# A change to a kernel

A Trainium2 kernel in Tile for eight cores. Each change is traced through the code before it is run; then its result is given, and at the end why.

## The inputs

From the reference program:

~~~python
D_MODEL = 1024
BATCH = 1
SEQ = 512
DEPTH = 1
GRID_W = 64
CTX_LEN = 256
F32 = jnp.float32
NORM_EPS = 1e-6
HG_HEADS = 4
HG_HEAD_DIM = 128
HG_WIDTH = HG_HEADS * HG_HEAD_DIM
HG_CHUNK = 32
HG_EXP_CLIP = 30.0
AT_HEADS = 8
AT_KV_HEADS = 2
AT_HEAD_DIM = 64
AT_GROUP = AT_HEADS // AT_KV_HEADS
AT_Q_BLOCK = 128
ROPE_THETA = 10000.0
HY_WIDTH = 512
HY_EMB_DIM = 33
HY_BANDS = (HY_EMB_DIM - 1) // 2
HY_FILTER_WIDTH = 64
HY_INNER = 2
HY_FAST_DECAY = 0.3
HY_SLOW_DECAY = 1.5
HY_TARGET = 1e-2
D_FF = 2816
SPLIT_SIZES = (HG_WIDTH, HG_WIDTH, HG_WIDTH, HG_WIDTH, HG_WIDTH,
               AT_HEADS * AT_HEAD_DIM, AT_KV_HEADS * AT_HEAD_DIM, AT_KV_HEADS * AT_HEAD_DIM,
               3 * HY_WIDTH, 3 * D_MODEL)
D_IN = sum(SPLIT_SIZES)
SPLIT_POINTS = tuple(sum(SPLIT_SIZES[:i + 1]) for i in range(len(SPLIT_SIZES) - 1))
kernel_name = "hybrid_dit_hgrn2_gqa_hyena_ctxprefix"
~~~

The reference program's inputs, by name, type and shape, before any split over the cores:

~~~text
x: bfloat16 [1, 512, 1024]
c: bfloat16 [1, 1024]
ctx: bfloat16 [1, 256, 1024]
c_ctx: bfloat16 [1024]
w_ada: bfloat16 [1, 1024, 6144]
b_ada: bfloat16 [1, 6144]
g_pre_mix: bfloat16 [1, 1024]
g_post_mix: bfloat16 [1, 1024]
g_pre_ffn: bfloat16 [1, 1024]
g_post_ffn: bfloat16 [1, 1024]
w_in: bfloat16 [1, 1024, 7936]
hg_lower_bounds: bfloat16 [1, 2, 512]
hg_norm: bfloat16 [1, 128]
q_norm: bfloat16 [1, 64]
k_norm: bfloat16 [1, 64]
hy_conv_w: bfloat16 [1, 3, 1536]
hy_conv_b: bfloat16 [1, 1536]
hy_w1: bfloat16 [1, 33, 64]
hy_b1: bfloat16 [1, 64]
hy_wi: bfloat16 [1, 2, 64, 64]
hy_bi: bfloat16 [1, 2, 64]
hy_freq: bfloat16 [1, 64]
hy_w_last: bfloat16 [1, 64, 1024]
hy_bias: bfloat16 [1, 512]
w_oa: bfloat16 [1, 512, 1024]
w_ob: bfloat16 [1, 512, 1024]
w_oc: bfloat16 [1, 512, 1024]
w_out: bfloat16 [1, 1024, 1024]
w_up: bfloat16 [1, 1024, 5632]
ffn_conv_w: bfloat16 [1, 3, 5632]
ffn_conv_b: bfloat16 [1, 5632]
w_down: bfloat16 [1, 2816, 1024]
~~~

## The kernel

This version passes the check below. Parts that the changes do not touch are left out, as marked.

~~~python
import math
import ml_dtypes
import numpy as np
import concourse.bass as bass
from concourse import mybir
F32 = mybir.dt.float32
BF = mybir.dt.bfloat16
U8 = mybir.dt.uint8
AF = mybir.ActivationFunctionType
OP = mybir.AluOpType
GROUPS = [list(range(8))]
EPS = 1e-6
L = 512
ds = bass.ds
def input_shard_spec():
    c8 = ("core_a", "core_b", "hbm")
    return {
        "w_oa": (None, None, c8),
        "w_ob": (None, None, c8),
        "w_oc": (None, None, c8),
        "w_down": (None, c8, None),
    }
def _tables():
# ... lines 24 to 41 left out
    dft = np.stack([np.cos(ang), np.sin(ang)], axis=1)
# ... lines 43 to 45 left out
    col = np.tile(np.arange(64), rows).astype(np.float32)
# ... lines 47 to 89 left out
def kernel(tc, ins, outs, dbg=None):
    nc = tc.nc
    T = {k: nc.inline_tensor(v, name="tab_" + k) for k, v in _tables().items()}
# ... lines 93 to 101 left out
    ):
        def S(name, shape, dt=BF):
            return sb.tile(list(shape), dt, name=name)
        def temps(tag, bufs):
            return lambda name, shape, dt=BF: wk.tile(list(shape), dt, name=name, tag=tag, bufs=bufs)
        VH, VT, VY = temps("th", 4), temps("ta", 5), temps("ty", 4)
        def banks(tag, bufs):
            return lambda shape, dt=F32: psp.tile(list(shape), dt, name=tag, tag=tag, bufs=bufs)
        PA, PS, PC = banks("pa", 2), banks("ps", 2), banks("pc", 2)
        PB = lambda shape, dt=F32: PS([128, 1024], F32)
        def gather(dst, src_, stream, whole=None):
            with tc.collective(
                replica_groups=GROUPS, shared_outs=[dst if whole is None else whole], sems=1, stream=stream
            ) as cc:
                n = cc.remote_dma_broadcast_einops(dst, src_, remote_sem=cc.sems[0], repeat="R p f -> S p R f")
                cc.wait_inc(cc.sems[0], n, acquire=[dst if whole is None else whole])
        def dump(name, ap):
            if dbg is not None:
                dbg(nc, name, ap)
        ident = S("ident", [128, 128])
        VA = S("VA", [16, 128])
        VB = S("VB", [10, 128])
        VB2 = S("VB2", [28, 128])
        vh = S("vh", [128, 28], F32)
        VC = S("VC", [4, 64])
        VC2 = S("VC2", [17, 64])
        VD = S("VD", [8, 384])
# ... lines 129 to 135 left out
        wxv = S("wxv", [128, 8, 128])
# ... lines 137 to 143 left out
        cf = S("cf", [128, 12 + 128], F32)
        wl = S("wl", [64, 2, 64])
        decay = S("decay", [128, 4, 64], F32)
        cb = S("cb", [128, 512 + 1024])
        dft = S("dft", [128, 4, 2, L])
# ... lines 149 to 161 left out
        def load(out_, in_, lag=2):
            d = sp.dma_start(out=out_, in_=in_)
            if len(big) >= lag:
                tc.add_manual_dep(
                    d.ins,
                    big[-lag].ins.name,
                    mybir.DependencyInfo(mybir.DependencyClass.Sync, mybir.DependencyReason.DATA),
                    reason="few loads in flight",
                )
            big.append(d)
# ... lines 172 to 187 left out
        def win(out_, col, n):
            load(out_, w_in[:, :, ds(col, n)])
# ... lines 190 to 208 left out
        sp.dma_start(
            out=wl[:],
            in_=ins["hy_w_last"][0].rearrange("a (g c) -> a g c", g=2)[:, :, ds(pid * 64, 64)],
        )
        sp.dma_start(out=decay[:], in_=T["decay"][:, :, ds(pid * 64, 64)])
        win(w5[:, :, 3, :], hh * 128 + 2048, 128)
        win(wv[:, :, 0:128], hh * 128 + 1536, 128)
# ... lines 216 to 220 left out
        for q in range(2):
            load(dft[:, 2 * q : 2 * q + 2], T["dft"][:, 2 * q : 2 * q + 2, :, :])
        win(wxv[:, :, 0:64], pid * 64 + 3840, 64)
        win(wxv[:, :, 64:128], pid * 64 + 4352, 64)
        for g in range(3):
            win(wg[:, :, g, :], pid * 128 + 4864 + 1024 * g, 128)
# ... lines 227 to 250 left out
        dve.memset(epst[:], EPS)
        PSc = S("PSc", [128, 4, 257], F32)
        pe_ = PSc[:].rearrange("p (a b) c -> p a b c", b=2)
        dve.memset(pe_[:, :, 0, 256:257], 1.0)
        dve.memset(pe_[:, :, 1, 0:1], 1.0)
        zero1 = S("zero1", [128, 1], F32)
        dve.memset(zero1[:], 0.0)
        perm = cb[:, 0:512].rearrange("p (a b) -> p a b", a=4)
        sel = cb[:, 512:1536].rearrange("p (j g b) -> p j g b", j=2, g=4)
        quarter = S("quarter", [128, 4, 128])
        pool.memset(quarter[:], 0.0)
        for g in range(4):
            pool.memset(quarter[:, g, 32 * g : 32 * g + 32], 1.0)
        gate = [None]
        inphase = []
        def order(inst, after):
            tc.add_manual_dep(
                inst.ins,
                after.ins.name,
                mybir.DependencyInfo(mybir.DependencyClass.NoSync, mybir.DependencyReason.DATA),
                reason="table",
            )
        def phase(setname):
            g = act.preload_act_table_set(setname)
            for i_ in inphase:
                order(g, i_)
            inphase.clear()
            inphase.append(g)
            gate[0] = g
        def ACT(*a, **k):
            r = act.activation(*a, **k)
            if gate[0] is not None:
                order(r, gate[0])
            inphase.append(r)
            return r
        def sigmoids(f, k, z):
            n_ = z.shape[-1]
            t_ = wk.tile([128, 2, 256], F32, name="tnh", tag="ty", bufs=4)
            tv_ = t_[:] if len(z.shape) == 3 else t_[:, 0, :]
            ACT(tv_, z, AF.Tanh, scale=0.5)
            dve.tensor_scalar(f, tv_, 0.5, 0.5, OP.mult, OP.add)
            act.activation(k, tv_, AF.Identity, bias=half[:], scale=-0.5)
        def rstd_from(out_ap, in_ap, n):
            ACT(out_ap, in_ap, AF.Ln, bias=epst[0 : out_ap.shape[0], :], scale=1.0 / n)
            ACT(out_ap, out_ap, AF.Exp, scale=-0.5)
        gate[0] = g0
        inphase.append(g0)
        with tc.high_priority():
# ... lines 299 to 301 left out
            dve.tensor_tensor_reduce(
                sq[0:96, 512:1024], xo[:, 512:1024], xo[:, 512:1024], 1.0, 0.0, OP.mult, OP.add, ssq[:, 1:2]
            )
            rs = S("rs", [96, 1], F32)
            nv = S("nv", [96, 1], F32)
            drs = S("drs", [96, 96])
            dve.tensor_tensor(nv[:], ssq[:, 0:1], ssq[:, 1:2], OP.add)
            rstd_from(rs[:], nv[:], 1024)
            phase("silu_and_others")
            drsi = dve.tensor_scalar(drs[:], ident[0:96, 0:96], rs[:], None, OP.mult)
            xt = S("xt", [128, 2, 4, 96])
            xa = x[:].rearrange("p a c -> p (a c)").rearrange("p (g r k t) -> p g r k t", g=2, r=8, k=4)
            for g in range(2):
                b = PA([128, 4, 96])
                for k in range(4):
                    c0 = g * 512 + k * 128
                    pe.matmul(b[:, k, :], xo[:, c0 : c0 + 128], drs[:], start=True, stop=True)
                if g == 0:
                    dve.tensor_copy(xt[:, g], b[:])
                else:
                    act.copy(xt[:, g], b[:])
            def xgather(g):
                gather(xa[:, g].rearrange("p r k t -> p r (k t)"), xt[:, g].rearrange("p k t -> p (k t)"), "x%d" % g, xa[:, g])
            xgather(0)
        with tc.high_priority():
            bk = PA([128, 16], BF)
            pe.transpose(bk[:], VA[:], ident[0:16, 0:16])
            src = S("src", [128, 8, 2])
            ACT(src[:].rearrange("p k s -> p s k"), bk[:].rearrange("p (s k) -> p s k", s=2), AF.Silu)
            bk = PA([128, 10], BF)
            pe.transpose(bk[:], VB[:, :], ident[0:10, 0:10])
            vb = S("vb", [128, 10], F32)
            dve.tensor_copy(vb[:], bk[:])
# ... lines 335 to 341 left out
            modi = dve.tensor_tensor(
                mod[:],
                b[:].rearrange("p (j s) -> p j s", s=2),
                vb[:, 8:10].unsqueeze(2).to_broadcast([128, 2, 2]),
                OP.add,
            )
            mall = S("mall", [128, 16, 2], F32)
            gather(mall[:].rearrange("p (r j) s -> p r (j s)", r=8), mod[:].rearrange("p j s -> p (j s)"), "ada", mall[:])
        modp = S("modp", [128, 4], F32)
        pi = pool.tensor_copy(modp[:], mod[:].rearrange("p j s -> p (j s)"))
        with tc.high_priority(), tc.issue_after(pi.ins):
            xgather(1)
        gs1 = S("gs1", [128, 8, 2], F32)
        with tc.high_priority():
            dve.scalar_tensor_tensor(
                gs1[:], mall[:, 8:16, :], 1.0, vb[:, 0:8].unsqueeze(2).to_broadcast([128, 8, 2]), OP.add, OP.mult
            )
            hx = S("hx", [128, 8, 768])
            for k in range(8):
                xk = xa[:, k // 4, :, k % 4, :]
                lastd = dve.tensor_scalar(
                    hx[:, k, 0:512].rearrange("p (r t) -> p r t", r=8),
                    xk[:, :, 0:64],
                    gs1[:, k, 0:1],
                    mall[:, k, 0:1],
                    OP.mult,
                    OP.add,
                )
                xc_ = hx[:, k, 512:768].rearrange("p (r t) -> p r t", r=8)
                if k % 2:
                    act.activation(xc_, xk[:, :, 64:96], AF.Identity, bias=mall[:, k, 1:2], scale=gs1[:, k, 1:2])
                else:
                    pool.tensor_scalar(xc_, xk[:, :, 64:96], gs1[:, k, 1:2], mall[:, k, 1:2], OP.mult, OP.add)
        dump("hx", hx[:])
        def proj(out_ap, lhs, rhs):
            for k in range(8):
                pe.matmul(out_ap, lhs(k), rhs(k), start=k == 0, stop=k == 7)
        own = lambda k: hx[:, k, ds(th * 256, 256)]
        oth = lambda k: hx[:, k, ds(256 - th * 256, 256)]
        ctxr = lambda k: hx[:, k, 512:768]
        allx = lambda k: hx[:, k, 0:512]
        bk = PC([128, 4], BF)
        order(pe.transpose(bk[0:64, 0:4], VC[:, :], ident[0:4, 0:4]), lastm)
        vc = S("vc", [64, 4], F32)
        order(dve.tensor_copy(vc[:], bk[0:64, 0:4]), modi)
        frs = S("frs", [64, 1], F32)
        dve.tensor_scalar(frs[:], vc[:, 3:4], 1.0 / (2 * math.pi), None, OP.mult)
        order(dve.tensor_copy(hw1[:], hw1b[:]), modi)
        order(dve.tensor_copy(hwi[:], hwib[:]), modi)
        MAGIC = 12582912.0
        hall = S("hall", [64, 8, 64])
        curs = [zT[:]]
        def fstep(j):
            cur = curs[0]
            b = PC([64, 64])
            pe.matmul(b[:], hw1[:] if j == 0 else hwi[:, j - 1, :], cur, start=True, stop=True)
            y = wk.tile([64, 64], F32, name="fy", tag="fy", bufs=2)
            yi = dve.tensor_scalar(y[:], b[:], vc[:, j : j + 1], frs[:], OP.add, OP.mult)
            kf = wk.tile([64, 64], F32, name="fk", tag="fk", bufs=1)
            dve.tensor_scalar(kf[:], y[:], MAGIC, MAGIC, OP.add, OP.subtract)
            dve.tensor_tensor(y[:], y[:], kf[:], OP.subtract)
            h_ = S("fh%d" % j, [64, 64], F32 if j < 2 else BF)
            ACT(h_[:], y[:], AF.Sin, scale=2 * math.pi * (1 - 1e-6))
            curs[0] = h_[:]
            if j == 2:
                gather(hall[:], curs[0], "filt")
        for j in range(3):
            fstep(j)
# ... lines 410 to 412 left out
        def alt(tile_ap, m, lo, hi, slot_stride=256):
            base = tile_ap[:, 0, lo:hi]
            return bass.AP(
                base.tensor, base.offset, [list(base.ap[0]), [2 * m, (hi - lo) // (2 * m)], [slot_stride + m, 2], [1, m]]
            )
        b = PA([128, 2, 256])
        for g in range(2):
            proj(b[:, g, :], lambda k: w5[:, k, 1 + g, :], own)
        sigmoids(Tf[:], Kt[:], b[:])
        b = PC([128, 2, 256])
        for g in range(2):
            proj(b[:, g, :], lambda k: w5[:, k, 1 + g, :], ctxr)
        fc = VH("fc", [128, 2, 256], F32)
        kc = VH("kc", [128, 2, 256], F32)
        sigmoids(fc[:], kc[:], b[:])
        bq = PA([128, 256])
        proj(bq[:], lambda k: w5[:, k, 0, :], own)
        q0 = S("q0", [128, 256])
        dve.tensor_copy(q0[:], bq[:])
        dve.tensor_tensor(Qt[:, 0, :], bq[:], Tf[:, 1, :], OP.mult)
        dve.tensor_tensor(Qt[:, 1, :], bq[:], Tf[:, 0, :], OP.mult)
        K0 = S("K0", [128, 256])
        dve.tensor_tensor(K0[:], Kt[:, 0, :], Kt[:, 1, :], OP.add)
        AT = S("AT", [128, 6, 256])
        atdiag = bass.AP(AT[:].tensor, AT[:].offset, [list(AT[:].ap[0]), [384, 2], [1, 128]])
        b = PA([128, 2, 128])
        for c in range(2):
            pe.matmul(b[:, c, :], K0[:, c * 128 : c * 128 + 128], q0[:, c * 128 : c * 128 + 128], start=True, stop=True)
        dve.tensor_copy(atdiag, b[:])
        Tms = [Tf]
        def level(l):
            Tm = Tms[0]
            m = 1 << l
            nb = 256 // m
            if l < 7:
                b = PA([128, 2, 128])
                for c in range(2):
                    for e in range(2):
                        pe.matmul(
                            b[:, c, :].rearrange("p (a e m) -> p a e m", e=2, m=m)[:, :, e, :],
                            Kt[:, 1 - e, c * 128 : c * 128 + 128],
                            Qt[:, e, c * 128 : c * 128 + 128].rearrange("p (a e m) -> p a e m", e=2, m=m)[:, :, e, :],
                            start=True,
                            stop=True,
                        )
            else:
                b = PA([128, 2, 128])
                pe.matmul(b[:, 0, :], Kt[:, 0, 0:128], Qt[:, 1, 128:256], start=True, stop=True)
                pe.matmul(b[:, 1, :], Kt[:, 1, 128:256], Qt[:, 0, 0:128], start=True, stop=True)
            kv = alt(Kt[:], m, 0, 256)
            qv = alt(Qt[:], m, 0, 256)
            t0 = Tm[:, 0, 0:1]
            pstep = list(t0.ap[0])
            kt_in = bass.AP(t0.tensor, t0.offset + 1, [pstep, [2, nb // 2], [nb - 1, 2], [0, m]])
            qt_in = bass.AP(t0.tensor, t0.offset + nb + 1, [pstep, [2, nb // 2], [-nb - 1, 2], [0, m]])
            dve.tensor_tensor(qv, qv, qt_in, OP.mult)
            if l < 7:
                pool.tensor_tensor(kv, kv, kt_in, OP.mult)
                dve.copy_predicated(
                    atdiag, mask[:, l, :].unsqueeze(1).to_broadcast([128, 2, 128]), b[:]
                )
                Tn = S("T%d" % (l + 1), [128, 2, nb // 2], F32)
                tv = Tm[:].rearrange("p s (a e) -> p s a e", e=2)
                dve.tensor_tensor(Tn[:], tv[:, :, :, 0], tv[:, :, :, 1], OP.mult)
                Tms[0] = Tn
            else:
                act.copy(AT[:, 0, 128:256], b[:, 0, :])
                act.copy(AT[:, 1, 0:128], b[:, 1, :])
        level(0)
        b = PC([128, 256])
        proj(b[:], lambda k: w5[:, k, ds(2 - th, 1), :].rearrange("p a c -> p (a c)"), oth)
        fo = VH("fo", [128, 256], F32)
        ko = VH("ko", [128, 256], F32)
# ... lines 486 to 502 left out
        for i, n in enumerate((128, 128, 96)):
            load(wdn[0:n, i, :], ins["w_down"][0, i * 128 : i * 128 + n, :])
        t1 = PS([128, 2, 512])
        t2 = PS([128, 2, 512])
        bqa, bkx = t1[:, 0, 0:256], t1[:, 1, :]
        bkc = t2[0:64, 0, 0:256]
        bk = PC([128, 20], BF)
        bt = PC([128, 5])
        for hf_ in range(2):
            hp = slice(hf_ * 64, hf_ * 64 + 64)
            pe.transpose(bk[hp, 0:15], VC2[0:15, :], ident[0:15, 0:15])
            pe.matmul(bt[hp, 0:4], VC2[:, :], ident[0:17, 1 + hf_ : 11 + hf_ : 3], start=True, stop=True)
            pe.matmul(bt[hp, 4:5], VC2[:, :], ident[0:17, 15 + hf_ : 16 + hf_], start=True, stop=True)
        v2 = S("v2", [128, 15], F32)
        wx0 = S("wx0", [128, 5], F32)
        act.copy(v2[:], bk[:, 0:15])
        act.copy(wx0[:], bt[:])
        hyd, qn, kn = (v2[:, i : i + 1] for i in (12, 13, 14))
# ... lines 521 to 550 left out
        for s in range(2):
            dve.tensor_tensor(kzr[:, s, :], kz[:, 0:512], ropek[:, s, :], OP.mult)
        level(3)
        vall = S("vall", [128, 6, 192])
        def vt(i2):
            b = PC([128, 2, 192])
            for i in range(2):
                t0 = (i2 * 2 + i) * 128
                for k in range(8):
                    pe.matmul(b[:, i, :], hx[:, k, t0 : t0 + 128], wv[:, k, :], start=k == 0, stop=k == 7)
            act.copy(vall[:, 2 * i2 : 2 * i2 + 2, :], b[:])
        vt(0)
        level(4)
        bsq = t2[:, 1, 0:256]
        pe.matmul(bsq, bones[:], sqq[:], start=True, stop=True)
        t3 = PS([128, 1024])
        pe.matmul(t3[:, 0:512], ones[0:64, :], sqk[:, 0:512], start=True, stop=True)
        pe.matmul(t3[:, 512:768], ones[0:64, :], sqk[:, 512:768], start=True, stop=True)
        rq = VT("rq", [128, 256], F32)
        rk = S("rk", [128, 768], F32)
        rstd_from(rq[:], bsq, 64)
        rstd_from(rk[:], t3[:, 0:768], 64)
        vt(1)
        level(5)
        t4 = PS([128, 2, 512])
        for s in range(2):
            pe.matmul(t4[:, 0, 0:256], perm[:, s, :], qzr[:, s, :], start=s == 0, stop=s == 1)
        qrT = S("qrT", [128, 256])
        dve.tensor_tensor(qrT[:], t4[:, 0, 0:256], rq[:], OP.mult)
        krT = S("krT", [128, 768])
        t5 = PS([128, 1024])
        for s in range(2):
            pe.matmul(t5[:, 0:512], perm[0:64, 2 + s, :], kzr[:, s, :], start=s == 0, stop=s == 1)
        pe.matmul(t5[:, 512:768], perm[0:64, 2, :], kz[:, 512:768], start=True, stop=True)
        dve.tensor_tensor(krT[:], t5[:, 0:768], rk[:], OP.mult)
        vt(2)
        vtok = vall[:, :, 0:128]
        zb = zero1[:].to_broadcast([128, 256])
        def scan_suffix(slot, f):
            dve.tensor_tensor_scan(PSc[:, slot, 0:256][:, ::-1], f[:, ::-1], zb, 1.0, OP.mult, OP.add)
        def scan_prefix(slot, f):
            dve.tensor_tensor_scan(PSc[:, slot, 1:257], f, zb, 1.0, OP.mult, OP.add)
        scan_suffix(0, fc[:, 0, :])
        scan_prefix(1, fc[:, 1, :])
        scan_suffix(2, fo[:])
        scan_prefix(3, fo[:])
        Kc = S("Kc", [128, 2, 256])
        Ko = S("Ko", [128, 2, 256])
        pool.tensor_tensor(Kc[:, 0, :], kc[:, 0, :], PSc[:, 0, 1:257], OP.mult)
        pool.tensor_tensor(Kc[:, 1, :], kc[:, 1, :], PSc[:, 1, 0:256], OP.mult)
        pool.tensor_tensor(Ko[:, 0, :], ko[:], PSc[:, 2, 1:257], OP.mult)
        pool.tensor_tensor(Ko[:, 1, :], ko[:], PSc[:, 3, 0:256], OP.mult)
        cq = S("cq", [128, 2], F32)
        dve.scalar_tensor_tensor(
            cq[:], tht[:, ::-1], PSc[:, 2, 0:1], tht[:], OP.mult, OP.add
        )
        level(6)
        b = PC([128, 4, 128])
        for i in range(4):
            pe.matmul(b[:, i, :], hall[:, 2 * i : 2 * i + 2, :].rearrange("a r t -> a (r t)"), wl[:].rearrange("a g c -> a (g c)"), start=True, stop=True)
        hf = VY("hf", [128, 4, 2, 64], F32)
        for g in range(2):
            dve.tensor_tensor(hf[:, :, g, :], b[:, :, g * 64 : g * 64 + 64], decay[:], OP.mult)
        hsd = S("hsd", [128, 4, 2, 64])
        dve.tensor_tensor(hsd[:, :, 0, :], hf[:, :, 0, :], hf[:, :, 1, :], OP.add)
        dve.tensor_tensor(hsd[:, :, 1, :], hf[:, :, 0, :], hf[:, :, 1, :], OP.subtract)
        kr_ = S("kfr", [128, 4, 64], F32)
        ki_ = S("kfi", [128, 2, 4, 64], F32)
        level(7)
        mneg = S("mneg", [128, 4], F32)
        psm = S("psm", [128, 4], F32)
        PT = S("PT", [128, 4, 6, 128])
        pbf = [VT("pbf", [128, 768]) for t in range(4)]
        bm = S("bm", [128, 256])
        stiles = {}
        def score(t):
            i, j = t // 2, t % 2
            hp = slice(64 * j, 64 * j + 64)
            st = PS([128, 1024])
            lhs = qrT[hp, i * 128 : i * 128 + 128]
            pe.matmul(st[:, 0:512], lhs, krT[hp, 0:512], start=True, stop=True)
            pe.matmul(st[:, 512:768], lhs, krT[hp, 512:768], start=True, stop=True)
            stiles[t] = st
        def soft(t):
            st = stiles[t]
            dve.reduce_max(mneg[:, t : t + 1], st[:, 0:768], axis=mybir.AxisListType.X, negate=True)
            ACT(pbf[t][:], st[:, 0:768], AF.Exp, bias=mneg[:, t : t + 1], accum_out=psm[:, t : t + 1])
            dve.reciprocal(psm[:, t : t + 1], psm[:, t : t + 1])
        def ptr(t):
            i, j = t // 2, t % 2
            b = PA([128, 6, 128], BF)
            for c in range(6):
                pe.transpose(b[:, c, :], pbf[t][:, c * 128 : c * 128 + 128], ident[:])
            if t % 2:
                act.copy(PT[:, t], b[:])
            else:
                dve.tensor_copy(PT[:, t], b[:])
        pvs = {}
        def pv(t):
            b = PA([128, 64])
            for c in range(6):
                pe.matmul(b[:], PT[:, t, c, :], vall[:, c, 128:192], start=c == 0, stop=c == 5)
            ob = wk.tile([128, 64], BF, name="ob", tag="ob", bufs=4)
            dve.tensor_scalar(ob[:], b[:], psm[:, t : t + 1], None, OP.mult)
            pvs[t] = ob
        gz = S("gz", [128, 3, 512])
        gt = gz
        def gate_z(g):
            b = PC([128, 512])
            proj(b[:], lambda k: wg[:, k, g, :], allx)
            act.copy(gz[:, g, :], b[:])
        dgx = S("dgx", [128, 3, 128])
        dg0 = S("dg0", [128, 3, 64])
        for t_ in range(3):
            dve.tensor_scalar(dgx[:, t_, :], ident[:], wx0[:, t_ : t_ + 1], None, OP.mult)
            dve.tensor_scalar(dg0[h2_, t_, :], ident[h2_, 64:128], v2[h2_, 3 * t_ : 3 * t_ + 1], None, OP.mult)
        zx = S("zx", [128, 514])
        dve.memset(zx[:, 0:514:513], 0.0)
        score(0)
        score(1)
        Qc = S("Qc", [128, 2, 256])
        for s in range(2):
            dve.tensor_scalar(Qc[:, s, :], Qt[:, s, :], cq[:, s : s + 1], None, OP.mult)
        b = PA([128, 2, 256])
        for c in range(2):
            pe.matmul(
                b[:, c, :],
                Ko[:, ds(1 - th, 1), c * 128 : c * 128 + 128].rearrange("p a c -> p (a c)"),
                Qt[:, ds(th, 1), :].rearrange("p a c -> p (a c)"),
                start=True,
                stop=True,
            )
        act.copy(AT[:, 2:4, :], b[:])
        b = PA([128, 2, 256])
        for c in range(2):
            pe.matmul(b[:, c, :], Kc[:, 0, c * 128 : c * 128 + 128], Qc[:, 1, :], start=True, stop=False)
            pe.matmul(b[:, c, :], Kc[:, 1, c * 128 : c * 128 + 128], Qc[:, 0, :], start=False, stop=True)
        dve.tensor_copy(AT[:, 4:6, :], b[:])
        dump("AT", AT[:])
        bxv = PC([128, 512])
        proj(bxv[:], lambda k: wxv[:, k, :], allx)
        act.copy(zx[:, 1:513], bxv[:])
        soft(0)
        def kd(ft):
            b = PC([128, 2, 128])
            for cs in range(2):
                for i in range(4):
                    pe.matmul(
                        b[:, cs, :],
                        dft[:, i, cs, ft * 128 : ft * 128 + 128],
                        hsd[:, i, :, :].rearrange("p g c -> p (g c)"),
                        start=i == 0,
                        stop=i == 3,
                    )
            t1 = wk.tile([128, 2, 64], F32, name="kt", tag="kt", bufs=2)
            act.activation(t1[:, 0, :], b[:, 1, 0:64], AF.Copy, scale=cf[:, 4 + ft : 5 + ft])
            act.activation(t1[:, 1, :], b[:, 1, 64:128], AF.Copy, scale=cf[:, 8 + ft : 9 + ft])
            dve.scalar_tensor_tensor(
                kr_[:, ft, :], b[:, 0, 0:64], cf[:, ft : ft + 1], t1[:, 0, :], OP.mult, OP.add
            )
            dve.scalar_tensor_tensor(
                ki_[:, 0, ft, :], b[:, 0, 64:128], cf[:, 4 + ft : 5 + ft], t1[:, 1, :], OP.mult, OP.add
            )
        bo = PA([128, 256])
        for n_, c in enumerate((0, 1, 2, 3, 4, 5)):
            if c < 2:
                lhs = vtok[:, ds(th * 2 + c, 1), :].rearrange("p a c -> p (a c)")
            elif c < 4:
                lhs = vtok[:, ds(2 - th * 2 + (c - 2), 1), :].rearrange("p a c -> p (a c)")
            else:
                lhs = vtok[:, c, :]
            pe.matmul(bo[:], lhs, AT[:, c, :], start=n_ == 0, stop=n_ == 5)
        sqo = VH("sqo", [128, 256])
        act.activation(sqo[:], bo[:], AF.Square)
        b = PA([128, 256])
        pe.matmul(b[:], ones[:], sqo[:], start=True, stop=True)
        rso = VH("rso", [128, 256], F32)
        rstd_from(rso[:], b[:], 128)
        og = VH("og", [128, 256], F32)
        dve.scalar_tensor_tensor(og[:], bo[:], wx0[:, 4:5], zs[:], OP.mult, OP.mult)
        am = S("am", [128, 256])
        dve.tensor_tensor(am[:], og[:], rso[:], OP.mult)
        dump("am", am[:])
        c_all = S("c_all", [128, 8, 256])
        a_all = ada1
        b_all = S("b_all", [128, 8, 256])
        gather(a_all[:], am[:], "a")
        kd(0)
        soft(1)
        b = PC([128, 512])
        for t_ in range(3):
            pe.matmul(b[:], dgx[:, t_, :], zx[:, t_ : t_ + 512], start=t_ == 0, stop=t_ == 2)
        cvx = VY("cvx", [64, 512], F32)
        act.activation(cvx[:], b[0:64, :], AF.Identity, bias=wx0[0:64, 3:4])
        u = S("u", [64, 512])
        dve.scalar_tensor_tensor(u[:], b[64:128, :], wx0[64:128, 3:4], cvx[:], OP.add, OP.mult)
        ptr(0)
        pv(0)
        score(2)
        kd(1)
        b = PC([128, 4, 64], BF)
        for i in range(4):
            pe.transpose(b[:, i, :], u[:, i * 128 : i * 128 + 128], ident[0:64, 0:64])
        uT = S("uT", [128, 4, 64])
        act.copy(uT[:], b[:])
        ptr(1)
        pv(1)
        score(3)
        soft(2)
        b = PC([64, 512])
        for t_ in range(3):
            pe.matmul(b[:], dg0[h2_, t_, :], z0[h2_, t_ : t_ + 512], start=t_ == 0, stop=t_ == 2)
        cv0 = S("cv0", [64, 512], F32)
        act.activation(cv0[:], b[:], AF.Identity, bias=v2[0:64, 9:10])
        kd(2)
        kd(3)
        dve.tensor_scalar(ki_[:, 1], ki_[:, 0], -1.0, None, OP.mult)
        bU = PC([128, 2, 4, 64])
        for ft in range(4):
            for cs in range(2):
                for i in range(4):
                    pe.matmul(
                        bU[:, cs, ft, :],
                        dft[:, i, cs, ft * 128 : ft * 128 + 128],
                        uT[:, i, :],
                        start=i == 0,
                        stop=i == 3,
                    )
        y1 = VY("y1", [128, 2, 4, 64], F32)
        y2 = VY("y2", [128, 2, 4, 64], F32)
        dve.tensor_tensor(y1[:], bU[:], kr_[:].unsqueeze(1).to_broadcast([128, 2, 4, 64]), OP.mult)
        dve.tensor_tensor(y2[:, 0], bU[:, 1], ki_[:, 0], OP.mult)
        dve.tensor_tensor(y2[:, 1], bU[:, 0], ki_[:, 1], OP.mult)
        Y = S("Y", [128, 2, 4, 64])
        dve.tensor_tensor(Y[:], y1[:], y2[:], OP.add)
        soft(3)
        ptr(2)
        pv(2)
        gate_z(0)
        ptr(3)
        pv(3)
        b = PA([128, 256], BF)
        for t in range(4):
            j, i = t % 2, t // 2
            pe.transpose(b[64 * j : 64 * j + 64, i * 128 : i * 128 + 128], pvs[t][:], ident[:])
        act.copy(bm[:], b[:])
        dump("bm", bm[:])
        gather(b_all[:], bm[:], "b")
        by = PC([64, 512])
        for cs in range(2):
            for ft in range(4):
                pe.matmul(by[:], Y[:, cs, ft, :], dft[:, ft, cs, :], start=cs == 0 and ft == 0, stop=cs == 1 and ft == 3)
        ct = VY("ct", [128, 256], F32)
        cm = S("cm", [128, 256])
        for h in range(2):
            hp, ht = slice(64 * h, 64 * h + 64), slice(256 * h, 256 * h + 256)
            dve.scalar_tensor_tensor(ct[hp, :], u[:, ht], hyd[0:64, :], by[:, ht], OP.mult, OP.add)
            dve.tensor_tensor(cm[hp, :], ct[hp, :], cv0[:, ht], OP.mult)
        dump("cm", cm[:])
        gather(c_all[:], cm[:], "c")
        gate_z(1)
        gate_z(2)
        bk = PC([128, 28], BF)
        pe.transpose(bk[:], VB2[:], ident[0:28, 0:28])
        dve.tensor_copy(vh[:], bk[:])
        b = PC([128, 4])
        for j in range(4):
            for k in range(8):
                pe.matmul(
                    b[:, j : j + 1], ada2[:, k, j * 128 : j * 128 + 128], src[:, k, 0:1], start=k == 0, stop=k == 7
                )
        mod2 = S("mod2", [128, 4], F32)
        dve.tensor_tensor(mod2[:], b[:], vh[:, 0:4], OP.add)
        mall2 = S("mall2", [128, 32], F32)
        gather(mall2[:].rearrange("p (r j) -> p r j", r=8), mod2[:], "ada2", mall2[:])
        b = PC([128, 24], BF)
        for i, n_ in enumerate((128, 128, 96)):
            pe.transpose(b[0:n_, i * 8 : i * 8 + 8], VD[:, i * 128 : i * 128 + n_], ident[0:8, 0:8])
        vd = S("vd", [128, 24], F32)
        dve.tensor_copy(vd[:, 0:16], b[:, 0:16])
        dve.tensor_copy(vd[0:96, 16:24], b[0:96, 16:24])
        vdr = vd[:].rearrange("p (i r a) -> p i r a", i=3, r=4)
        b = PC([128, 8, 64], BF)
        for k in range(8):
            pe.transpose(b[:, k, :], xc[:, k * 128 : k * 128 + 128], ident[0:64, 0:64])
        xT = S("xT", [128, 8, 64])
        act.copy(xT[:], b[:])
        gm8 = S("gm8", [128, 8], F32)
        gs8 = S("gs8", [128, 8], F32)
        g5 = S("g5", [128, 8], F32)
        dve.tensor_tensor(gm8[:], mall2[:, 0:8], vh[:, 4:12], OP.mult)
        dve.scalar_tensor_tensor(gs8[:], mall2[:, 16:24], 1.0, vh[:, 12:20], OP.add, OP.mult)
        dve.tensor_tensor(g5[:], mall2[:, 24:32], vh[:, 20:28], OP.mult)
        sh8 = mall2[:, 8:16]
        wvf = wv[:].rearrange("p k c -> p (k c)").rearrange("p (z k t) -> p z k t", z=3, k=8)
        GS, SH, x1 = wvf[:, 0], wvf[:, 1], wvf[:, 2]
        pool.tensor_copy(GS, gs8[:].unsqueeze(2).to_broadcast([128, 8, 64]))
        pool.tensor_copy(SH, sh8.unsqueeze(2).to_broadcast([128, 8, 64]))
        b = PC([128, 256])
        for j in range(2):
            for g in range(4):
                dg = wk.tile([128, 128], BF, name="dg", tag="dg", bufs=2)
                dve.tensor_scalar(dg[:], ident[:], g5[:, 2 * g + j : 2 * g + j + 1], None, OP.mult)
                pe.matmul(b[:, j * 128 : j * 128 + 128], quarter[:, g, :], dg[:], start=g == 0, stop=g == 3)
        G5 = S("G5", [128, 256], F32)
        act.copy(G5[:], b[:])
        phase("sigmoid_and_others")
        for g in range(3):
            ACT(gt[:, g, :], gz[:, g, :], AF.Sigmoid)
        phase("natural_log_exp_and_others")
        ba = PA([128, 512])
        for k in range(4):
            pe.matmul(ba[:], woa[:, k, :], a_all[:, 2 * k : 2 * k + 2, :].rearrange("p a t -> p (a t)"), start=k == 0, stop=k == 3)
        bb = PA([128, 512])
        for k in range(4):
            pe.matmul(bb[:], wob[:, k, :], b_all[:, 2 * k : 2 * k + 2, :].rearrange("p a t -> p (a t)"), start=k == 0, stop=k == 3)
        bct = PS([128, 2, 512])
        bc = [bct[:, h, 0:256] for h in range(2)]
        for k in range(8):
            for h in range(2):
                hp = slice(64 * h, 64 * h + 64)
                pe.matmul(bc[h], woc[hp, k, :], c_all[hp, k, :], start=k == 0, stop=k == 7)
        m1 = VY("m1", [128, 512])
        m2 = VY("m2", [128, 512])
        m3 = VY("m3", [128, 512])
        mT = S("mT", [128, 512])
        dve.tensor_tensor(m1[:], ba[:], gt[:, 0, :], OP.mult)
        dve.tensor_tensor(m2[:], bb[:], gt[:, 1, :], OP.mult)
        dve.tensor_tensor(m1[:], m1[:], m2[:], OP.add)
        for h in range(2):
            ht = slice(256 * h, 256 * h + 256)
            dve.tensor_tensor(m3[:, ht], bc[h], gt[:, 2, ht], OP.mult)
        dve.tensor_tensor(
            mT[:].rearrange("p (s h t) -> p h s t", s=8, h=2),
            m1[:].rearrange("p (h s t) -> p h s t", s=8, h=2),
            m3[:].rearrange("p (h s t) -> p h s t", s=8, h=2),
            OP.add,
        )
        dump("mT", mT[:])
# ... lines 890 to 901 left out
        def over_ch(ap):
            return ap.unsqueeze(2).to_broadcast([128, 8, 64])
        def over_blk(ap):
            return ap.unsqueeze(1).to_broadcast([128, 8, 64])
        def tok_rstd(name, src_ap):
            sq = VH(name + "q", [128, 8, 64])
            act.activation(sq[:], src_ap, AF.Square)
            b = PC([128, 64])
            for blk in range(8):
                pe.matmul(b[:], ones[:], sq[:, blk, :], start=blk == 0, stop=blk == 7)
            r = S(name, [128, 64], F32)
            rb = S(name + "b", [128, 64])
            ACT(r[:], b[:], AF.Ln, bias=epst[:], scale=1.0 / 1024)
            ACT(rb[:], r[:], AF.Exp, scale=-0.5)
            return rb
# ... lines 917 to 957 left out
        NI = (128, 128, 96)
# ... lines 959 to 1062 left out
~~~

## The check

Each version is built for the chip and then run in the instruction-level simulator with its race detector on. The run must end, and the outputs must be finite and agree with the reference within bounds. A version can fail by a data race, a semaphore race, a deadlock, NaN or inf, wrong values, a read of memory that it has not written, or a refusal by the build. The simulator fills memory that was never written with NaN and refuses most reads of bytes that still belong to an earlier tile. Tile gives a tile its slot at its first write; tiles of one tag take their slots in the order in which the code first writes them, while other ready work may be reordered; a deadlock over slots is found when the kernel is built. The race detector takes semaphore waits and drains, with what follows from them, as order. Queue order serves between TensorE's matmuls and transposes, except in the row-tile case below; on another engine it does not order a compute instruction's write after an earlier compute instruction's read, whatever the distance. It also counts as data races, when nothing orders them, two engines on one PSUM bank and 32-partition quadrant, reads included; two matmuls from different row tiles of one tiling mode into one bank and quadrant; and two Pool instructions in which different Q7 cores both read or both write the same 16 partitions, the cores being counted from each operand's start partition. A wait on an engine's compute instruction covers its earlier compute instructions. Most reads of SBUF or PSUM bytes last written under another tensor's name are refused, padding included.

## Change 1, to the kernel above

~~~diff
--- before.py
+++ after.py
@@ -257,10 +257,6 @@
         dve.memset(zero1[:], 0.0)
         perm = cb[:, 0:512].rearrange("p (a b) -> p a b", a=4)
         sel = cb[:, 512:1536].rearrange("p (j g b) -> p j g b", j=2, g=4)
-        quarter = S("quarter", [128, 4, 128])
-        pool.memset(quarter[:], 0.0)
-        for g in range(4):
-            pool.memset(quarter[:, g, 32 * g : 32 * g + 32], 1.0)
         gate = [None]
         inphase = []
         def order(inst, after):
@@ -353,11 +349,13 @@
             xgather(1)
         gs1 = S("gs1", [128, 8, 2], F32)
         with tc.high_priority():
-            dve.scalar_tensor_tensor(
+            gsi = dve.scalar_tensor_tensor(
                 gs1[:], mall[:, 8:16, :], 1.0, vb[:, 0:8].unsqueeze(2).to_broadcast([128, 8, 2]), OP.add, OP.mult
             )
             hx = S("hx", [128, 8, 768])
             for k in range(8):
+                if k == 4:
+                    mid = lastd
                 xk = xa[:, k // 4, :, k % 4, :]
                 lastd = dve.tensor_scalar(
                     hx[:, k, 0:512].rearrange("p (r t) -> p r t", r=8),
@@ -397,6 +395,8 @@
             pe.matmul(b[:], hw1[:] if j == 0 else hwi[:, j - 1, :], cur, start=True, stop=True)
             y = wk.tile([64, 64], F32, name="fy", tag="fy", bufs=2)
             yi = dve.tensor_scalar(y[:], b[:], vc[:, j : j + 1], frs[:], OP.add, OP.mult)
+            if j > 0:
+                order(yi, (gsi, mid)[j - 1])
             kf = wk.tile([64, 64], F32, name="fk", tag="fk", bufs=1)
             dve.tensor_scalar(kf[:], y[:], MAGIC, MAGIC, OP.add, OP.subtract)
             dve.tensor_tensor(y[:], y[:], kf[:], OP.subtract)
@@ -440,6 +440,7 @@
             pe.matmul(b[:, c, :], K0[:, c * 128 : c * 128 + 128], q0[:, c * 128 : c * 128 + 128], start=True, stop=True)
         dve.tensor_copy(atdiag, b[:])
         Tms = [Tf]
+        lvq = [None]
         def level(l):
             Tm = Tms[0]
             m = 1 << l
@@ -465,7 +466,7 @@
             pstep = list(t0.ap[0])
             kt_in = bass.AP(t0.tensor, t0.offset + 1, [pstep, [2, nb // 2], [nb - 1, 2], [0, m]])
             qt_in = bass.AP(t0.tensor, t0.offset + nb + 1, [pstep, [2, nb // 2], [-nb - 1, 2], [0, m]])
-            dve.tensor_tensor(qv, qv, qt_in, OP.mult)
+            lvq[0] = dve.tensor_tensor(qv, qv, qt_in, OP.mult)
             if l < 7:
                 pool.tensor_tensor(kv, kv, kt_in, OP.mult)
                 dve.copy_predicated(
@@ -583,11 +584,23 @@
             pe.matmul(t5[:, 0:512], perm[0:64, 2 + s, :], kzr[:, s, :], start=s == 0, stop=s == 1)
         pe.matmul(t5[:, 512:768], perm[0:64, 2, :], kz[:, 512:768], start=True, stop=True)
         dve.tensor_tensor(krT[:], t5[:, 0:768], rk[:], OP.mult)
+        b = PC([128, 4, 128])
+        for i in range(4):
+            pe.matmul(b[:, i, :], hall[:, 2 * i : 2 * i + 2, :].rearrange("a r t -> a (r t)"), wl[:].rearrange("a g c -> a (g c)"), start=True, stop=True)
+        hf = VY("hf", [128, 4, 2, 64], F32)
+        for g in range(2):
+            dve.tensor_tensor(hf[:, :, g, :], b[:, :, g * 64 : g * 64 + 64], decay[:], OP.mult)
+        hsd = S("hsd", [128, 4, 2, 64])
+        dve.tensor_tensor(hsd[:, :, 0, :], hf[:, :, 0, :], hf[:, :, 1, :], OP.add)
+        dve.tensor_tensor(hsd[:, :, 1, :], hf[:, :, 0, :], hf[:, :, 1, :], OP.subtract)
+        kr_ = S("kfr", [128, 4, 64], F32)
+        ki_ = S("kfi", [128, 2, 4, 64], F32)
         vt(2)
         vtok = vall[:, :, 0:128]
+        level(6)
         zb = zero1[:].to_broadcast([128, 256])
         def scan_suffix(slot, f):
-            dve.tensor_tensor_scan(PSc[:, slot, 0:256][:, ::-1], f[:, ::-1], zb, 1.0, OP.mult, OP.add)
+            order(dve.tensor_tensor_scan(PSc[:, slot, 0:256][:, ::-1], f[:, ::-1], zb, 1.0, OP.mult, OP.add), lvq[0])
         def scan_prefix(slot, f):
             dve.tensor_tensor_scan(PSc[:, slot, 1:257], f, zb, 1.0, OP.mult, OP.add)
         scan_suffix(0, fc[:, 0, :])
@@ -604,18 +617,26 @@
         dve.scalar_tensor_tensor(
             cq[:], tht[:, ::-1], PSc[:, 2, 0:1], tht[:], OP.mult, OP.add
         )
-        level(6)
-        b = PC([128, 4, 128])
-        for i in range(4):
-            pe.matmul(b[:, i, :], hall[:, 2 * i : 2 * i + 2, :].rearrange("a r t -> a (r t)"), wl[:].rearrange("a g c -> a (g c)"), start=True, stop=True)
-        hf = VY("hf", [128, 4, 2, 64], F32)
-        for g in range(2):
-            dve.tensor_tensor(hf[:, :, g, :], b[:, :, g * 64 : g * 64 + 64], decay[:], OP.mult)
-        hsd = S("hsd", [128, 4, 2, 64])
-        dve.tensor_tensor(hsd[:, :, 0, :], hf[:, :, 0, :], hf[:, :, 1, :], OP.add)
-        dve.tensor_tensor(hsd[:, :, 1, :], hf[:, :, 0, :], hf[:, :, 1, :], OP.subtract)
-        kr_ = S("kfr", [128, 4, 64], F32)
-        ki_ = S("kfi", [128, 2, 4, 64], F32)
+        def kd(ft):
+            b = PC([128, 2, 128])
+            for cs in range(2):
+                for i in range(4):
+                    pe.matmul(
+                        b[:, cs, :],
+                        dft[:, i, cs, ft * 128 : ft * 128 + 128],
+                        hsd[:, i, :, :].rearrange("p g c -> p (g c)"),
+                        start=i == 0,
+                        stop=i == 3,
+                    )
+            t1 = wk.tile([128, 2, 64], F32, name="kt", tag="kt", bufs=2)
+            act.activation(t1[:, 0, :], b[:, 1, 0:64], AF.Copy, scale=cf[:, 4 + ft : 5 + ft])
+            act.activation(t1[:, 1, :], b[:, 1, 64:128], AF.Copy, scale=cf[:, 8 + ft : 9 + ft])
+            dve.scalar_tensor_tensor(
+                kr_[:, ft, :], b[:, 0, 0:64], cf[:, ft : ft + 1], t1[:, 0, :], OP.mult, OP.add
+            )
+            dve.scalar_tensor_tensor(
+                ki_[:, 0, ft, :], b[:, 0, 64:128], cf[:, 4 + ft : 5 + ft], t1[:, 1, :], OP.mult, OP.add
+            )
         level(7)
         mneg = S("mneg", [128, 4], F32)
         psm = S("psm", [128, 4], F32)
@@ -668,6 +689,9 @@
         dve.memset(zx[:, 0:514:513], 0.0)
         score(0)
         score(1)
+        bxv = PC([128, 512])
+        proj(bxv[:], lambda k: wxv[:, k, :], allx)
+        act.copy(zx[:, 1:513], bxv[:])
         Qc = S("Qc", [128, 2, 256])
         for s in range(2):
             dve.tensor_scalar(Qc[:, s, :], Qt[:, s, :], cq[:, s : s + 1], None, OP.mult)
@@ -687,30 +711,24 @@
             pe.matmul(b[:, c, :], Kc[:, 1, c * 128 : c * 128 + 128], Qc[:, 0, :], start=False, stop=True)
         dve.tensor_copy(AT[:, 4:6, :], b[:])
         dump("AT", AT[:])
-        bxv = PC([128, 512])
-        proj(bxv[:], lambda k: wxv[:, k, :], allx)
-        act.copy(zx[:, 1:513], bxv[:])
         soft(0)
-        def kd(ft):
-            b = PC([128, 2, 128])
-            for cs in range(2):
-                for i in range(4):
-                    pe.matmul(
-                        b[:, cs, :],
-                        dft[:, i, cs, ft * 128 : ft * 128 + 128],
-                        hsd[:, i, :, :].rearrange("p g c -> p (g c)"),
-                        start=i == 0,
-                        stop=i == 3,
-                    )
-            t1 = wk.tile([128, 2, 64], F32, name="kt", tag="kt", bufs=2)
-            act.activation(t1[:, 0, :], b[:, 1, 0:64], AF.Copy, scale=cf[:, 4 + ft : 5 + ft])
-            act.activation(t1[:, 1, :], b[:, 1, 64:128], AF.Copy, scale=cf[:, 8 + ft : 9 + ft])
-            dve.scalar_tensor_tensor(
-                kr_[:, ft, :], b[:, 0, 0:64], cf[:, ft : ft + 1], t1[:, 0, :], OP.mult, OP.add
-            )
-            dve.scalar_tensor_tensor(
-                ki_[:, 0, ft, :], b[:, 0, 64:128], cf[:, 4 + ft : 5 + ft], t1[:, 1, :], OP.mult, OP.add
-            )
+        b = PC([128, 512])
+        for t_ in range(3):
+            pe.matmul(b[:], dgx[:, t_, :], zx[:, t_ : t_ + 512], start=t_ == 0, stop=t_ == 2)
+        cvx = VY("cvx", [64, 512], F32)
+        act.activation(cvx[:], b[0:64, :], AF.Identity, bias=wx0[0:64, 3:4])
+        u = S("u", [64, 512])
+        dve.scalar_tensor_tensor(u[:], b[64:128, :], wx0[64:128, 3:4], cvx[:], OP.add, OP.mult)
+        soft(1)
+        kd(0)
+        ptr(0)
+        pv(0)
+        score(2)
+        b = PC([128, 4, 64], BF)
+        for i in range(4):
+            pe.transpose(b[:, i, :], u[:, i * 128 : i * 128 + 128], ident[0:64, 0:64])
+        uT = S("uT", [128, 4, 64])
+        act.copy(uT[:], b[:])
         bo = PA([128, 256])
         for n_, c in enumerate((0, 1, 2, 3, 4, 5)):
             if c < 2:
@@ -735,36 +753,17 @@
         a_all = ada1
         b_all = S("b_all", [128, 8, 256])
         gather(a_all[:], am[:], "a")
-        kd(0)
-        soft(1)
-        b = PC([128, 512])
-        for t_ in range(3):
-            pe.matmul(b[:], dgx[:, t_, :], zx[:, t_ : t_ + 512], start=t_ == 0, stop=t_ == 2)
-        cvx = VY("cvx", [64, 512], F32)
-        act.activation(cvx[:], b[0:64, :], AF.Identity, bias=wx0[0:64, 3:4])
-        u = S("u", [64, 512])
-        dve.scalar_tensor_tensor(u[:], b[64:128, :], wx0[64:128, 3:4], cvx[:], OP.add, OP.mult)
-        ptr(0)
-        pv(0)
-        score(2)
         kd(1)
-        b = PC([128, 4, 64], BF)
-        for i in range(4):
-            pe.transpose(b[:, i, :], u[:, i * 128 : i * 128 + 128], ident[0:64, 0:64])
-        uT = S("uT", [128, 4, 64])
-        act.copy(uT[:], b[:])
         ptr(1)
         pv(1)
         score(3)
         soft(2)
+        kd(2)
         b = PC([64, 512])
         for t_ in range(3):
             pe.matmul(b[:], dg0[h2_, t_, :], z0[h2_, t_ : t_ + 512], start=t_ == 0, stop=t_ == 2)
         cv0 = S("cv0", [64, 512], F32)
         act.activation(cv0[:], b[:], AF.Identity, bias=v2[0:64, 9:10])
-        kd(2)
-        kd(3)
-        dve.tensor_scalar(ki_[:, 1], ki_[:, 0], -1.0, None, OP.mult)
         bU = PC([128, 2, 4, 64])
         for ft in range(4):
             for cs in range(2):
@@ -784,9 +783,10 @@
         Y = S("Y", [128, 2, 4, 64])
         dve.tensor_tensor(Y[:], y1[:], y2[:], OP.add)
         soft(3)
+        kd(3)
+        dve.tensor_scalar(ki_[:, 1], ki_[:, 0], -1.0, None, OP.mult)
         ptr(2)
         pv(2)
-        gate_z(0)
         ptr(3)
         pv(3)
         b = PA([128, 256], BF)
@@ -808,8 +808,6 @@
             dve.tensor_tensor(cm[hp, :], ct[hp, :], cv0[:, ht], OP.mult)
         dump("cm", cm[:])
         gather(c_all[:], cm[:], "c")
-        gate_z(1)
-        gate_z(2)
         bk = PC([128, 28], BF)
         pe.transpose(bk[:], VB2[:], ident[0:28, 0:28])
         dve.tensor_copy(vh[:], bk[:])
@@ -848,12 +846,17 @@
         pool.tensor_copy(SH, sh8.unsqueeze(2).to_broadcast([128, 8, 64]))
         b = PC([128, 256])
         for j in range(2):
-            for g in range(4):
-                dg = wk.tile([128, 128], BF, name="dg", tag="dg", bufs=2)
-                dve.tensor_scalar(dg[:], ident[:], g5[:, 2 * g + j : 2 * g + j + 1], None, OP.mult)
-                pe.matmul(b[:, j * 128 : j * 128 + 128], quarter[:, g, :], dg[:], start=g == 0, stop=g == 3)
+            dg = wk.tile([128, 4, 32], BF, name="dg", tag="dg", bufs=2)
+            g5j = g5[:].rearrange("p (g j) -> p g j", j=2)[:, :, j]
+            dve.tensor_copy(dg[:], g5j.unsqueeze(2).to_broadcast([128, 4, 32]))
+            pe.matmul(
+                b[:, j * 128 : j * 128 + 128], dg[:].rearrange("p g t -> p (g t)"), ident[:], start=True, stop=True
+            )
         G5 = S("G5", [128, 256], F32)
         act.copy(G5[:], b[:])
+        gate_z(0)
+        gate_z(1)
+        gate_z(2)
         phase("sigmoid_and_others")
         for g in range(3):
             ACT(gt[:, g, :], gz[:, g, :], AF.Sigmoid)
~~~

### Trace

1. The diff in order.
 - `quarter` and its Pool memsets are removed.
 - `gsi` and `mid` are named; `order(yi, (gsi, mid)[j - 1])` is added for j = 1, 2.
 - `lvq[0]` records the q product of each level.
 - The filter block (`b = PC([128, 4, 128])`, `hf`, `hsd`, `kr_`, `ki_`) moves before `vt(2)`; `level(6)` moves before the scans; `scan_suffix` is ordered after `lvq[0]`.
 - `def kd` moves up.
 - The `bxv` block moves to just after `score(1)`.
 - The `u` block, `soft(1)`, `kd(0)`, `ptr(0)`, `pv(0)`, `score(2)` and `uT` move before `bo`.
 - After `gather(..., "a")` come `kd(1)`, `ptr(1)`, `pv(1)`, `score(3)`, `soft(2)`, `kd(2)`, `cv0`, `bU`.
 - `kd(3)` and the `ki_[:, 1]` negation move after `Y` and `soft(3)`.
 - The three `gate_z` calls move after `G5`.
 - The g5 expansion becomes a broadcast copy plus a matmul against `ident`.

2. Is `quarter` still used? Its only printed reader was the removed matmul. Part of the tail is left out, so nothing is claimed about unseen lines; the printed ones leave no reader.

3. Can the new table-step edges close a cycle? At k = 4, `mid` is `lastd` from k = 3, which reads `xa` group 0, `gs1` and `mall`. `gsi` reads `mall` and `vb`. Neither reads `hall` or any `fh` tile. For j = 0 there is no edge, for j = 1 the edge is from `gsi`, for j = 2 from `mid`. Both sources are DVE instructions traced earlier and independent of fstep. The edges only point forward, so there is no cycle.

4. Do the level(6) and scan moves break data? `level(6)` works on `Kt`, `Qt`, `atdiag` and `Tms[0]`; the scans read `fc`, `fo` and write `PSc`, disjoint from those. `lvq[0]` at the first `scan_suffix` is the l = 6 product, already issued on DVE. `Kc`, `Ko` and `cq` follow the scans as before. `T7` is written in level(6), before level(7) reads it. This closes.

5. Filter block and `VY` slots. `hf` is written from `b` and `decay`, and both `hsd` halves follow. Its inputs `hall` and `wl` have earlier writers: the gather in fstep j = 2 and the printed DMA. `hf` keeps its place before `cvx`, `y1`, `y2` in tag ty, and its last reader is the subtraction into `hsd`, so its slot is released without anything later.

6. PSUM slots, two each for PA, PS and PC. `score(0)` and `score(1)` hold both PS slots; `soft(0)` frees the first, and `score(2)` follows `soft(0)`. `score(3)` follows `soft(1)`, which is earlier now. PA: `ptr(0)` and `pv(0)` take a slot each, with readers that need no later PA tile; `bo` then stays until `og`, and the tile for `rso` takes the other. `ptr(1)` waits for one of them. PC: `bxv`, the conv tile, kd(0) and the `uT` tile each have immediate readers. No cycle appears.

7. Are the moved reads of `zx` fed? `zx[:, 0:514:513]` writes columns 0 and 513, and `act.copy(zx[:, 1:513], bxv[:])` writes 1..512. The taps read `t_ : t_ + 512` for t_ = 0, 1, 2, columns 0 to 513. `dgx` is written before. The `u` product then precedes the transpose into `uT`. This closes.

8. Does the new `G5` equal the old? Old: row m in 32g..32g+31, column n receives `g5[n, 2g+j]`, rounded to BF. New: `dg[n, g, t] = g5[n, 2g+j]`, and the matmul computes `lhsT.T @ rhs`, so out[m, n] = dg[n, m] with m = 32g + t. For m = 0 it is `g5[n, j]`; for m = 40, g = 1, `g5[n, 2+j]`; for m = 127, `g5[n, 6+j]`. These are the same values with the same BF rounding. The operands are SBUF, output j takes columns 128j..128j+127 of one bank, and the second `start=True` comes after the first single-matmul group is complete. This closes.

9. The gates: each `gate_z(g)` fills `gz[:, g, :]` from `wg` and `hx` and precedes the Sigmoid. No printed line overwrites `hx` or `wg` between the old and new places; `GS`, `SH` and `x1` live in `wv`. This closes on the printed lines.

10. Who writes `kr_` and `ki_` before the frequency product? The writers are inside kd: `kr_[:, ft, :]` and `ki_[:, 0, ft, :]`. Calls up to the product are kd(0), kd(1) and kd(2), so ft = 0, 1 and 2 are filled. The product then reads:
 `dve.tensor_tensor(y1[:], bU[:], kr_[:].unsqueeze(1)...)`, all four ft;
 `dve.tensor_tensor(y2[:, 0], bU[:, 1], ki_[:, 0], OP.mult)`, all four ft;
 `dve.tensor_tensor(y2[:, 1], bU[:, 0], ki_[:, 1], OP.mult)`, the whole negated half.
 Only after `Y` and `soft(3)` come `kd(3)` and `dve.tensor_scalar(ki_[:, 1], ki_[:, 0], -1.0, ...)`.

11. Could any line fill these bytes first? `kr_` is fp32 [128, 4, 64]: 1024 bytes per partition, of which kd(0..2) write 768. Bytes 768..1023 have no writer. `ki_` is 2048 bytes: 0..767 are written, 768..1023 await kd(3), and 1024..2047 await the negation. Neither tile is memset. Both names are created by `S` with no earlier use.

12. Could the scheduler lift kd(3) ahead of the product? Dependencies follow traced order: kd(3)'s write to `kr_[:, 3, :]` is a write after the read in `y1`, and the negation is a write after the read in `y2[:, 1]`. Tracking holds the writers behind the readers, so no schedule repairs this, and it is ordered rather than a race.

13. How does it show? The first such read is `y1`'s, of `kr_[:, 3, :]`. If those bytes are untouched they carry the NaN fill, which would spread through `Y` into `by`, `cm` and the outputs; if they belonged to an earlier tile, the read is refused. Either way the root is a read without a writer under that name, met in the `y1` instruction before any output exists.

14. Weighing. Steps 2 to 9 leave no fault on printed lines. Steps 10 to 12 give a certain one on every schedule: `y1` and `y2` read `kr_` ft = 3, `ki_[:, 0]` ft = 3 and all of `ki_[:, 1]` before any write. The forecast is a failure by a read of unwritten memory, with NaN propagation as the nearest alternative label.

Verdict before the run: it reads memory that it has not written, or goes out of bounds (chance of passing: 2 in 100).

### Result

The version read memory that it had not written, or went out of bounds.

~~~text
concourse.bass_interp.WorkerFailure: Worker process crashed during simulation: 1 (exit code 1), 2 (exit code 1), 4 (exit code 1), 6 (exit code 1), 7 (exit code 1), 8 (exit code 1)
Worker 1 raised RuntimeError: Attempt to read data for sbuf tensor kfr_645 (id: 111) accessed memory that's partially uninitialized
(The other workers' errors are in this exception's `raised`, and on stderr.)
~~~

## Trying a fix

Steps 10 to 12 found it: `kfr_645` (id: 111), reported by worker 1, is `kr_`. Its "partially uninitialized" bytes are the ft = 3 quarter. `kd(3)` has to precede `y1`, and the negation the `y2[:, 1]` product; their former place before `bU` suffices and also feeds both `ki_` reads.

~~~diff
--- before.py
+++ after.py
@@ -765,4 +765,6 @@
         cv0 = S("cv0", [64, 512], F32)
         act.activation(cv0[:], b[:], AF.Identity, bias=v2[0:64, 9:10])
+        kd(3)
+        dve.tensor_scalar(ki_[:, 1], ki_[:, 0], -1.0, None, OP.mult)
         bU = PC([128, 2, 4, 64])
         for ft in range(4):
@@ -784,6 +786,4 @@
         dve.tensor_tensor(Y[:], y1[:], y2[:], OP.add)
         soft(3)
-        kd(3)
-        dve.tensor_scalar(ki_[:, 1], ki_[:, 0], -1.0, None, OP.mult)
         ptr(2)
         pv(2)
~~~

All four ft columns of `kr_` and `ki_[:, 0]`, then all of `ki_[:, 1]`, are written before `y1` and `y2` read them. `kd(3)` takes one of two PC slots and its readers need no later PC tile, so `bU` can follow. The `kt` tag has two slots, also freed locally. What remains is a fault hidden behind the early stop, chiefly in the moved gates, the new `G5` matmul or unprinted lines; that risk is modest. Chance of passing: 88 in 100.

The patched version passed the check.

The pass confirms that `kr_` and both halves of `ki_` are filled before they are read; it proves nothing on a chip, where the patched version was not run. The patch cures the fault. It gives up only the place of `kd(3)` and the negation after `soft(3)`. By the code, just after `kd(2)` or between the `bU` matmuls and `y1` would also do. The two hunks were run only together.

## Why change 1 failed

The deciding rule comes from the check's text: a read of memory that the version has not written fails it. Tile keeps a read and a later write of the same bytes in traced order, so the late writers could not feed the product. Before the change, `kd(3)` and the negation stood ahead of `bU`.

A chip would be harmed: by the code, `y1` and `y2` would multiply by whatever SBUF held, so `Y`, `by` and `cm` would be wrong (not run).

The trace in hindsight. The deciding step was 10, with 11 and 12 excluding another writer or an earlier placement of `kd(3)`; all three hold. The result settles the doubt in step 13: the read itself was refused, before NaN could spread. Steps 2, 3 and 9 kept to printed lines or to the order of the trace; the patched version's pass supports them in the simulator only. The unwritten parts of `ki_`, which the failing run did not reach, are written in time in the patched version.

To carry over. When calls that each fill one slice of a tile are moved, list the slices written before the first instruction that reads the whole tile, and do the same for anything derived from them, such as a negated copy.
